# A change to a kernel

A Trainium2 kernel in raw Bass. Each change is traced through the code before it is run; then its result is given, and at the end why.

## The inputs

From the reference program:

~~~python
D_MODEL = 1024
BATCH = 1
SEQ = 1024
DEPTH = 1
GRID_W = 64
CTX_LEN = 256
D_MIX = D_MODEL
F_WIDTH = D_MIX // 4
N_FGROUPS = 4
FGROUP_DIM = F_WIDTH // N_FGROUPS
SSD_WIDTH = D_MIX - F_WIDTH
SSD_HEAD_DIM = 64
SSD_HEADS = SSD_WIDTH // SSD_HEAD_DIM
SSD_GROUPS = 4
HEADS_PER_GROUP = SSD_HEADS // SSD_GROUPS
D_STATE = 128
BC_WIDTH = SSD_GROUPS * D_STATE
CONV_DIM = SSD_WIDTH + 2 * BC_WIDTH
D_CONV = 7
CHUNK = 128
XBC_OFF = F_WIDTH + SSD_WIDTH
IN_WIDTH = XBC_OFF + CONV_DIM + 2 * SSD_HEADS
D_FF = -(-8 * D_MODEL // (3 * 256)) * 256
N_MOD = 6
EPS = 1e-6
DEPTH_2 = 2
N_MIXERS = 2
N_ATTN_LAYERS = (DEPTH_2 + 1) // 2
N_POOL_LAYERS = DEPTH_2 // 2
N_HEADS = 16
QK_NOPE_DIM = 64
QK_ROPE_DIM = 32
V_HEAD_DIM = 64
Q_LORA_RANK = 256
KV_LORA_RANK = 128
ROPE_THETA = 10000.0
Q_BLOCK = 128
POOL_WINDOWS = (2, 4, 8, 16)
N_POOL_GROUPS = 4
POOL_GROUP_DIM = D_MODEL // N_POOL_GROUPS
N_EXPERT_GROUPS = 8
EXPERTS_PER_GROUP = 8
TOP_K_IN_GROUP = 2
D_EXPERT = 256
LN_EPS = 1e-5
def setup_inputs(seed=0):
    out = dict(first_inputs(seed))
    for name, value in second_inputs(seed + 1).items():
        if name != "x":
            out[name + "_2"] = value
    return out
def setup_inputs(seed=0):
    import zlib
    import numpy as np
    out = dict(_drawn_inputs(seed))
    spreads = {}
    factors = {'ctx': 3.363,
     'b_ada': 2.746,
     'conv_b': 6.462,
     'd_skip': 7.714,
     'mla_q_norm_2': 8.0,
     'mla_kv_norm_2': 8.0,
     'pool_b_2': 3.255,
     'moe_b_grp_2': 21.82,
     'moe_b_exp_2': 24.087}
    for name, (base, spread) in spreads.items():
        noise = np.random.default_rng([zlib.crc32(name.encode()), seed]).standard_normal(out[name].shape)
        drawn = base * np.exp(spread * noise) if base else spread * noise
        out[name] = __import__('jax').numpy.asarray(drawn.astype(out[name].dtype))
    for name, factor in factors.items():
        out[name] = (out[name] * factor).astype(out[name].dtype)
    return out
~~~

## The kernel

This version passes the check below. Parts that the changes do not touch are left out, as marked.

~~~python
from contextlib import ExitStack
import numpy as np
import concourse.bass as bass
from concourse import mybir
F32 = mybir.dt.float32
F32R = mybir.dt.float32r
I32 = mybir.dt.int32
U32 = mybir.dt.uint32
BF16 = mybir.dt.bfloat16
ALU = mybir.AluOpType
ACT = mybir.ActivationFunctionType
AX = mybir.AxisListType
ds = bass.ds
P = 128
L = 1024
D = 1024
LC = 256
NT = L // P
NTC = LC // P
KD = D // P
NMOD = 6
FW = 256
SW = 768
# ... lines 24 to 27 left out
CONV = 1792
NCV = CONV // P
# ... lines 30 to 40 left out
AH = 16
# ... lines 42 to 45 left out
DE = 256
# ... lines 47 to 108 left out
def modulation(nc, K, A):
    NTT = NT + NTC
    with ExitStack() as ctx:
        def sb(n, s, d=F32):
            return ctx.enter_context(nc.sbuf_tensor("ada_" + n, s, d))
# ... lines 114 to 128 left out
        with nc.Block() as block:
            @block.sync
            def _(sp):
                sp.dma_start(K.cst[:, :], A["consts"]).then_inc(small, 16)
                at = 0
                for name, n in vecs:
                    v = A[name]
                    flat = v if len(v.shape) == 1 else v.rearrange("a n -> (a n)")
                    sp.dma_start(rows[at:at + n, :], flat.rearrange("(a p) -> a p", p=P)).then_inc(small, 16)
                    at += n
                sp.dma_start(rows[at:at + KD, :], A["ln_g_2"][0, 1].rearrange("(a p) -> a p", p=P)).then_inc(small, 16)
# ... lines 140 to 168 left out
            def _(act):
                act.wait_ge(cols_ok, 1)
                act.activation(K.cT[:, :], K.cols[:, 0:16], ACT.Silu).then_inc(silu_ok, 1)
# ... lines 172 to 181 left out
            def _(dve):
                dve.wait_ge(rows_t, 1)
                dve.tensor_copy(K.cols[:, :], K.ps[7][:, 0:NCOL]).then_inc(cols_ok, 1)
# ... lines 185 to 202 left out
def rms_to_feature_major(nc, K, tag, src, norm, jobs, store=None, split=None, ahead=None, sums=None):
# ... lines 204 to 207 left out
    with ExitStack() as ctx:
# ... lines 209 to 217 left out
        with nc.Block() as block:
# ... lines 219 to 244 left out
            def _(dve):
# ... lines 246 to 254 left out
                for g, (k, t0, t, n, dst, A_, B_) in enumerate(groups):
                    if split:
                        dve.wait_ge(s_hi, g + 1)
                        cols = slice(t * P, (t + n) * P)
                        dve.tensor_tensor(split[1][:, k, cols], full[g % 4][:, :], split[0][:, k, cols].bitcast(F32), ALU.subtract).then_inc(s_lo, 1)
# ... lines 260 to 282 left out
def projection_weights(K):
    flat = K.XF[:, :, :].rearrange("p a b -> p (a b)")
    K.wz = flat[:, 0:6 * L].rearrange("p (k n) -> p k n", k=KD)
    K.wu = flat[:, 6 * L:8 * L].rearrange("p (k n) -> p k n", k=KD)
    K.late = [flat[:, 10 * L:12 * L], flat[:, 12 * L:14 * L]]
    K.z_in, K.u_in, K.dt_in, K.g_in = (K.sem("pj_" + n) for n in ("z_in", "u_in", "dt_in", "g_in"))
def load_projection_weights(sp, K, A):
    w_dram = A["w_in"][0].rearrange("(k p) n -> p k n", p=P)
    sp.dma_start(K.wdt[:, :, :], w_dram[:, :, DT0:INW]).then_inc(K.dt_in, 16)
    for h in range(2):
        ks = slice(4 * h, 4 * h + 4)
        sp.dma_start(K.wz[:, ks, :], w_dram[:, ks, FW:FW + SW]).then_inc(K.z_in, 16)
    sp.dma_start(K.wu, w_dram[:, :, 0:FW]).then_inc(K.u_in, 16)
def projections(nc, K, A):
    w_dram = A["w_in"][0].rearrange("(k p) n -> p k n", p=P)
    XF, XFc, HT, HTc, ZT = K.XF, K.XFc, K.HT, K.HTc, K.ZT
    V = XF[:, 10:14, :].rearrange("p a b -> p (a b)").rearrange("p (t n) -> p t n", n=512)
    HH, HHc, HL, HLc = K.HH, K.HHc, K.HL, K.HLc
    ps = K.ps
    wz, wu, wdt = K.wz, K.wu, K.wdt[:, :, :]
    uT = XF[:, 8:10, :]
    NCTX = 5
# ... lines 305 to 322 stand in the diff
        mm = [K.sem(f"pj_mm{s}") for s in range(2)]
        padded = [K.sem(f"pj_padded{s}") for s in range(2)]
        convd = [K.sem(f"pj_conv{s}") for s in range(2)]
        silud = [K.sem(f"pj_silu{s}") for s in range(2)]
        zero = K.sem("pj_zero")
        mod, bada = (acc[s][:, :, :].rearrange("p r n -> p (r n)") for s in range(2))
        b_in, l_mm, l_ev, l_tr, l_br, l_bv = (K.sem("pj_l" + n) for n in ("bin", "mm", "ev", "tr", "br", "bv"))
        l_in = [K.sem(f"pj_lin{s}") for s in range(2)]
        modT, l_ok, one = sb("modT", [P, 16]), K.sem("pj_lok"), sb("one", [P, P])
        ident = K.cst[:, C_ID:C_ID + P]
        GATES = [(K.G1, 0, 1, 0, 6), (K.G1, 1, 1, 1, 7), (K.G2, 0, 2, 2, 6), (K.G2, 1, 2, 3, 7)]
# ... lines 334 to 339 stand in the diff
                sp.dma_start(K.dskip[:, :], A["d_skip"].to_broadcast([P, NH])).then_inc(s_in, 16)
                for j in range(4):
                    for r in range(2):
                        at = 2048 * (r + 1) + 512 * j
                        sp.dma_start(bada[32 * j:32 * j + 1, r * 512:(r + 1) * 512], A["b_ada"][:, at:at + 512]).then_inc(b_in, 16)
                for n in range(2 * KD):
                    r, k = n // KD, n % KD
# ... lines 347 to 356 stand in the diff
                    for s in range(2):
                        sp.wait_ge(c_lo, i * 2 + (s - 1))
                        sp.dma_start(wbuf[:, s], w_dram[:, :, ds(FW + SW + i * 2 * P + s * P, P)]).then_inc(w_in[s], 16)
            @block.tensor
            def _(pe):
                for s in range(2):
# ... lines 363 to 386 stand in the diff
                        last.then_inc(dt_tr, 1)
                    if t == 4:
                        pe.wait_ge(dt_ok, 1)
                    for n in (2 * t, 2 * t + 1):
                        r, k = n // KD, n % KD
                        pe.wait_ge(l_in[n % 2], 16 * (n // 2 + 1))
                        for j in range(4):
# ... lines 394 to 406 stand in the diff
                    r, j, i = q // 8, (q // 4 + 2) % 4, q % 4
                    last = pe.transpose(ps[4 + q // 4][:, i:i + 1], mod[32 * j:32 * j + 1, r * 512 + i * P:r * 512 + (i + 1) * P],
                                        ident[32 * j:32 * j + 1, 32 * j:32 * j + 1])
                last.then_inc(l_tr, 1)
                pe.wait_ge(zero, 1)
                pe.wait_ge(l_ok, 4)
                for n, (G, h, r, j, bank) in enumerate(GATES):
                    if n >= 2:
                        pe.wait_ge(l_bv, n - 1)
                    pe.matmul(ps[bank][:, :], one[32 * j:32 * j + 1, :], mod[32 * j:32 * j + 1, (r - 1) * 512:r * 512],
                              start=True, stop=True).then_inc(l_br, 1)
                pe.wait_ge(u_ev, 4)
                for t in range(NT):
                    if t >= 2:
                        pe.wait_ge(v_ev, t - 1)
                    for m in range(2):
# ... lines 423 to 429 stand in the diff
                        pe.wait_ge(padded[s], i + base + 1)
                        for k in range(KD):
                            for w, high, n in ((w_hi, True, 0), (w_hi, False, 1), (w_lo, True, 2)):
                                for h in range(2):
                                    x = HH[h][:, k, :] if high else HL[:, k, h * 512:(h + 1) * 512]
                                    last = pe.matmul(ps[3 * s + h][:, :], w[s][:, k, :], x, start=k == 0 and n == 0, stop=k == KD - 1 and n == 2)
                                if with_ctx:
                                    x = HHc[:, k, :] if high else HLc[:, k, :]
                                    last = pe.matmul(ps[3 * s + 2][:, 0:LC], w[s][:, k, :], x, start=k == 0 and n == 0, stop=k == KD - 1 and n == 2)
                        last.then_inc(mm[s], 1)
                with pe.Fori(0, NCTX) as i:
                    pair(i, 0, True)
                with pe.Fori(0, NCV // 2 - NCTX) as i:
# ... lines 443 to 473 stand in the diff
                def padded_rows(i, base, s, with_ctx):
                    act.wait_ge(mm[s], i + (base + 2))
                    act.wait_ge(convd[s], i + (base + 1))
                    for h in range(2):
                        last = act.activation(pad[s][:, 8 * h:8 * h + 8, HALF:HALF + ROW],
                                              ps[3 * s + h][:, :].rearrange("p (r n) -> p r n", n=ROW), ACT.Copy)
                    if with_ctx:
                        last = act.activation(padc[s][:, HALF:HALF + LC], ps[3 * s + 2][:, 0:LC], ACT.Copy)
                    last.then_inc(padded[s], 1)
                def next_weights(i, base, s):
                    act.wait_ge(w_in[s], i * 16 + (16 * base + 32))
                    act.activation(w_hi[s][:, :, :], wbuf[:, s, :, :], ACT.Copy).then_inc(c_hi, 1)
                def silu(i, base, s, with_ctx):
                    act.wait_ge(convd[s], i + (base + 2))
                    last = act.activation(XF[:, ds(i * 2 + (2 * base + s), 1), :], acc[s][:, :, :].rearrange("p (o r) n -> p o (r n)", o=1), ACT.Silu)
                    if with_ctx:
                        last = act.activation(XFc[:, ds(i * 2 + (2 * base + s), 1), :], accc[s][:, :].rearrange("p (o n) -> p o n", o=1), ACT.Silu)
# ... lines 491 to 503 left out
                act.wait_ge(v_out, 16)
                for n in range(NCTX, NCV // 2):
                    for s in range(2):
                        padded_rows(0, n, s, False)
                        if n < NCV // 2 - 1:
                            next_weights(0, n, s)
                        silu(0, n - 1 + s, 1 - s, n == NCTX and s == 0)
                silu(0, NCV // 2 - 1, 1, False)
# ... lines 512 to 558 stand in the diff
                dve.wait_ge(l_ok, 4)
                dve.tensor_copy(K.B2[:, :], modT[:, 0:8])
                dve.scalar_tensor_tensor(out=K.A2[:, :], in0=modT[:, 8:16], scalar=1.0, in1=K.cols[:, 24:32], op0=ALU.add, op1=ALU.mult)
                dve.wait_ge(K.g_in, 32)
# ... lines 563 to 569 stand in the diff
                def pair(i, base, with_ctx, more=True):
                    for s in range(2):
                        m = (i + base) * 2 + s
                        dve.wait_ge(padded[s], i + base + 2)
                        dve.wait_ge(silud[s], i + base + 1)
                        for tap in range(TAPS):
                            w = cw[:, ds(m, 1), tap]
                            if tap == 0:
                                last = dve.tensor_scalar(acc[s][:, :, :], pad[s][:, :, 0:ROW], w, cb[:, ds(m, 1)], ALU.mult, ALU.add)
                                if with_ctx:
                                    last = dve.tensor_scalar(accc[s][:, :], padc[s][:, 0:LC], w, cb[:, ds(m, 1)], ALU.mult, ALU.add)
                            else:
                                last = dve.scalar_tensor_tensor(out=acc[s][:, :, :], in0=pad[s][:, :, tap:tap + ROW], scalar=w,
# ... lines 583 to 586 left out
                            if tap == 2 and more:
                                dve.wait_ge(c_hi, i * 2 + (2 * base + s + 3))
                                dve.tensor_tensor(w_lo[s][:, :, :], wbuf[:, s, :, :], w_hi[s][:, :, :].bitcast(F32), ALU.subtract).then_inc(c_lo, 1)
# ... lines 590 to 596 left out
def ssd(nc, K, A):
    XF, XFc, TOK, ps, cst = K.XF, K.XFc, K.TOK, K.ps, K.cst
    Y = XF[:, 0:6, :].rearrange("p a b -> p (a b)").rearrange("p (t n) -> p t n", n=SW)
    K.Y = Y
    ident = cst[:, C_ID:C_ID + P]
    xfc = XFc[:, :, :].rearrange("p a b -> p (a b)")
    NTT = NT + NTC
# ... lines 604 to 610 left out
    with ExitStack() as ctx:
        def sb(n, s, d=F32):
            return ctx.enter_context(nc.sbuf_tensor("sd_" + n, s, d))
# ... lines 614 to 632 left out
        K.v_back, K.z_back = K.sem("sd_vback"), K.sem("sd_zback")
        with nc.Block() as block:
            @block.sync
            def _(sp):
                sp.dma_start(K.V, K.vrow).then_inc(K.v_back, 16)
                sp.dma_start(K.ZT, K.zrow).then_inc(K.z_back, 16)
            @block.tensor
            def _(pe):
# ... lines 641 to 691 left out
                pe.wait_ge(one, 1)
# ... lines 693 to 732 left out
            def _(pool):
                pool.memset(ones[:, :], 1.0).then_inc(one, 1)
# ... lines 735 to 738 left out
                pool.wait_ge(ev_a, NTC)
                pool.wait_ge(ev_v, NTC)
# ... lines 741 to 762 left out
            def _(dve):
# ... lines 764 to 786 left out
                dve.tensor_tensor(W[:, :, :], Eend[:, :, :], cs[:, :, :], ALU.subtract).then_inc(ready, 1)
                dve.wait_ge(pre_a, 3)
                dve.tensor_tensor(W[:, :, :], W[:, :, :], dt[:, :, :], ALU.mult).then_inc(ready, 1)
                def stage_a(u):
                    d, t = units[u]
                    for b in range(4):
# ... lines 793 to 797 left out
                        else:
                            h = 4 * (b - 1)
                            dve.tensor_tensor(E[u % 2][:, h:h + 4, :], ps[n % 2][:, :].rearrange("p (g q) -> p g q", q=P),
                                              cs[:, t, d * NH + h:d * NH + h + 4].unsqueeze(2).to_broadcast([P, 4, P]), ALU.subtract).then_inc(a_v, 1)
# ... lines 802 to 842 left out
def mixer_output(nc, K, A):
    Y, ZT, V, HT, X, ps = K.Y, K.ZT, K.V, K.HT, K.X, K.ps
# ... lines 845 to 847 left out
    with ExitStack() as ctx:
        def sb(n, s, d=F32):
            return ctx.enter_context(nc.sbuf_tensor("mo_" + n, s, d))
# ... lines 851 to 859 left out
        with nc.Block() as block:
# ... lines 861 to 904 left out
            def _(act):
# ... lines 906 to 912 left out
                for n in range(4):
                    act.activation(HT[:, n // 2, (n % 2) * 512:(n % 2) * 512 + 512], ps[n][:, :], ACT.Copy).then_inc(f_ev, 1)
                for g in range(0, 2 * NJ, 2):
                    act.wait_ge(tr, g + 1)
                    act.activation(HT[:, 2 + g // 2, 0:512], ps[4 + g % 4][:, :], ACT.Identity,
                                   scale=K.cols[:, COL_GSSD + g // 2:COL_GSSD + g // 2 + 1], bias=0.0).then_inc(eva, 1)
# ... lines 919 to 930 left out
            def _(dve):
                dve.wait_ge(K.z_back, 16)
                for t in range(NT):
                    dve.tensor_tensor(Y[:, t, :], Y[:, t, :], ZT[:, t, :], ALU.mult).then_inc(gat, 1)
# ... lines 935 to 941 left out
                for g in range(1, 2 * NJ, 2):
                    dve.wait_ge(tr, g + 1)
                    dve.tensor_scalar(HT[:, 2 + g // 2, 512:1024], ps[4 + g % 4][:, :],
                                      K.cols[:, COL_GSSD + g // 2:COL_GSSD + g // 2 + 1], None, ALU.mult).then_inc(evv, 1)
# ... lines 946 to 963 left out
def load_gate_up(sp, A, w_raw, w_in, i, s, free=None):
# ... lines 965 to 969 left out
def gate_up(nc, K, A, HH, HL, w_raw, w_in, mid, d_raw, d_in):
    ps = K.ps
    UNITS = 2 * KF
    wd_dram = A["w_down"][0].rearrange("(f p) n -> p f n", p=P)
    with ExitStack() as ctx:
        def sb(n, s, d=F32):
            return ctx.enter_context(nc.sbuf_tensor("gu_" + n, s, d))
        w_hi = [sb(f"hi{j}", [P, KD, P], F32R) for j in range(2)]
        w_lo = [sb(f"lo{j}", [P, KD, P], F32R) for j in range(2)]
        u_hi, u_lo, u_mm = (K.sem("gu_" + n) for n in ("uhi", "ulo", "umm"))
        gate = [K.sem(f"gu_gate{s}") for s in range(2)]
        up = [K.sem(f"gu_up{s}") for s in range(2)]
        with nc.Block() as block:
# ... lines 983 to 991 left out
            def _(pe):
                pe.sem_inc(u_mm, 2)
                with pe.Fori(0, KF // 2) as i:
                    for s in range(2):
                        for j in range(2):
                            pe.wait_ge(u_lo, i * 4 + (2 * s + j + 3))
                            if j == 0:
                                pe.wait_ge(gate[s], i + 1)
# ... lines 1000 to 1005 left out
                            last.then_inc(u_mm, 1)
            @block.scalar
            def _(act):
                for s in range(2):
                    act.sem_inc(gate[s], 1)
                def split(i, s, j):
                    act.wait_ge(w_in[j], i * 32 + (16 * s + 16))
                    act.wait_ge(u_mm, i * 4 + (2 * s + j + 1))
                    act.activation(w_hi[j][:, :, :], w_raw[j][:, :, :], ACT.Copy).then_inc(u_hi, 1)
                def tile(i, s, more=True):
                    if more:
                        split(i + s, 1 - s, 0)
                    act.wait_ge(u_mm, i * 4 + (2 * s + 3))
                    for h in range(2):
                        last = act.activation(mid[:, ds(i * 2 + s, 1), h * 512:(h + 1) * 512], ps[4 * s + h][:, :].unsqueeze(1), ACT.Silu)
                    last.then_inc(gate[s], 1)
# ... lines 1022 to 1031 left out
            def _(dve):
                for s in range(2):
                    dve.sem_inc(up[s], 1)
                dve.sem_inc(u_lo, 2)
                def split(i, s, j):
                    dve.wait_ge(u_hi, i * 4 + (2 * s + j + 1))
                    dve.tensor_tensor(w_lo[j][:, :, :], w_raw[j][:, :, :], w_hi[j][:, :, :].bitcast(F32), ALU.subtract).then_inc(u_lo, 1)
                def tile(i, s, more=True):
                    if more:
                        split(i + s, 1 - s, 0)
                    dve.wait_ge(gate[s], i + 2)
                    dve.wait_ge(u_mm, i * 4 + (2 * s + 4))
# ... lines 1044 to 1056 left out
def down(nc, K, A, mid, d_raw, d_in):
    ps, X = K.ps, K.X
    GRP, HALFL = 4, 512
    wd_dram = A["w_down"][0].rearrange("(f p) n -> p f n", p=P)
    with ExitStack() as ctx:
        def sb(n, s, d=F32):
            return ctx.enter_context(nc.sbuf_tensor("dn_" + n, s, d))
# ... lines 1064 to 1072 left out
        def steps(eng, body, q, first, last):
            def one(f, i, s):
# ... lines 1075 to 1084 left out
        with nc.Block() as block:
# ... lines 1086 to 1094 left out
            def _(pe):
                pe.sem_inc(prod, 4)
# ... lines 1097 to 1110 left out
            def _(act):
                def split(q, f, n, slot, occ):
# ... lines 1113 to 1115 left out
                    act.activation(mh[slot][:, :, :], mid[:, ds(f, 1), q * HALFL:(q + 1) * HALFL], ACT.Copy).then_inc(d_hi, 1)
                def square_sums(q):
                    act.wait_ge(prod, KF * (q + 1) + 4)
                    for t in range(q * GRP, (q + 1) * GRP):
# ... lines 1120 to 1122 left out
                        act.sem_inc(sq, 1)
# ... lines 1124 to 1131 left out
            def _(dve):
                def split(q, f, n, slot, occ):
                    dve.wait_ge(d_hi, n + 1)
                    dve.tensor_tensor(dl[slot][:, :], d_raw[slot][:, 0, :], dh[slot][:, :].bitcast(F32), ALU.subtract)
                    dve.tensor_tensor(ml[slot][:, :, :], mid[:, ds(f, 1), q * HALFL:(q + 1) * HALFL], mh[slot][:, :, :].bitcast(F32), ALU.subtract).then_inc(d_lo, 1)
# ... lines 1137 to 1162 left out
def first_block(nc, K, A, lasting):
    with ExitStack() as ctx, ExitStack() as x_ctx, ExitStack() as h_ctx, ExitStack() as mid_ctx:
        def right(stack, n, s, d=F32):
            return stack.enter_context(nc.sbuf_tensor(n, s, d, side="right"))
        K.x_ss = right(ctx, "x_ss", [P, NT])
        K.G1, K.G2 = right(ctx, "G1", [P, D]), right(ctx, "G2", [P, D])
        with ExitStack() as under:
            high = right(under, "x1r", [P, 10 * D], F32R)
        half = high[:, 0:KD * 512], high[:, NT * SW:NT * SW + KD * 512]
        K.HH = [h.rearrange("p (k n) -> p k n", k=KD) for h in half]
        K.HHc = high[:, KD * 512:KD * 512 + KD * LC].rearrange("p (k n) -> p k n", k=KD)
        xreg = right(x_ctx, "x1", [P, 10 * D])
        K.XC = xreg[:, :].rearrange("p (t n) -> p t n", n=D)
        K.X = K.XC[:, 0:NT, :]
        K.ZT = xreg[:, 0:NT * SW].rearrange("p (t n) -> p t n", n=SW)
        K.V = xreg[:, NT * SW:NT * SW + NT * 512].rearrange("p (t n) -> p t n", n=512)
        with ExitStack() as under:
            low = right(under, "h1r", [P, 10 * D], F32R)
        K.HL = low[:, 0:KD * L].rearrange("p (k t) -> p k t", t=L)
        K.HLc = low[:, KD * L:KD * L + KD * LC].rearrange("p (k t) -> p k t", t=LC)
        hreg = right(h_ctx, "h1", [P, 10 * D])
        K.HT = hreg[:, 0:KD * L].rearrange("p (k t) -> p k t", t=L)
        K.HTc = hreg[:, KD * L:KD * L + KD * LC].rearrange("p (k t) -> p k t", t=LC)
        K.TOK = hreg[:, :].rearrange("p (t n) -> p t n", n=SW + 512)
        K.hraw = hreg[:, :]
# ... lines 1188 to 1193 stand in the diff
            projection_weights(K)
            modulation(nc, K, A)
            rms_to_feature_major(nc, K, "pre", None, K.XC, [(0, NT, K.HT, K.A1, K.B1), (NT, NTC, K.HTc, K.A1c, K.B1c)])
            projections(nc, K, A)
            K.clear()
# ... lines 1199 to 1201 left out
        with ExitStack() as h_split:
            HH, HL = (h_split.enter_context(nc.sbuf_tensor(n, [P, KD, L], F32R)) for n in ("h_hi", "h_lo"))
            w_raw = [h_split.enter_context(nc.sbuf_tensor(f"gu_raw{j}", [P, KD, P], F32)) for j in range(2)]
            w_in = [K.sem(f"gu_w{j}") for j in range(2)]
            with nc.sbuf_tensor("ffn_norm", [P, NT, D], F32) as xn:
                rms_to_feature_major(nc, K, "ffn", K.X, xn, [(0, NT, None, K.A2, K.B2)], store=K.xrow, split=(HH, HL), sums=K.x_ss,
                                     ahead=lambda sp: load_gate_up(sp, A, w_raw, w_in, 0, 0))
            x_ctx.close()
            mid = right(mid_ctx, "mid", [P, KF, L])
            d_raw = [right(mid_ctx, f"draw{s}", [P, 1, D])[:, :, :] for s in range(4)]
            d_in = [K.sem(f"dn_in{s}") for s in range(4)]
            gate_up(nc, K, A, HH, HL, w_raw, w_in, mid, d_raw, d_in)
        K.X = lasting.enter_context(nc.sbuf_tensor("x2", [P, NT, D], F32))[:, :, :]
        down(nc, K, A, mid, d_raw, d_in)
def latents(nc, K, A):
    X, HT, ps, cst = K.X, K.HT, K.ps, K.cst
# ... lines 1218 to 1221 left out
    with ExitStack() as ctx:
        def sb(n, s, d=F32):
            return ctx.enter_context(nc.sbuf_tensor("la_" + n, s, d))
# ... lines 1225 to 1233 left out
        (w_in, p_in, pr, tr0, ev0, mm, ev, sq, var, rt, rc, nm, rope, sins, tr, eva, evv, vmm, ve, one) = (K.sem("la_" + n) for n in (
# ... lines 1235 to 1238 left out
        with nc.Block() as block:
# ... lines 1240 to 1283 left out
            def _(act):
                for n in range(2 * NT):
                    t, h = n // 2, n % 2
                    act.wait_ge(tr0, n + 1)
                    act.activation(HT[:, 4 * h:4 * h + 4, t * P:(t + 1) * P], ps[n % 4][:, :].rearrange("p (k q) -> p k q", q=P), ACT.Copy).then_inc(ev0, 1)
# ... lines 1289 to 1291 left out
                for t in range(NT):
                    act.wait_ge(mm, t + 1)
                    act.activation(lat[:, t, :], ps[4 + t % 2][:, 0:LAT], ACT.Copy).then_inc(ev, 1)
# ... lines 1295 to 1302 left out
                for n in range(0, NS, 2):
# ... lines 1304 to 1308 left out
                    elif f == 3:
                        act.activation(K.KT[0][0][64:P, 0:512], ps[n % 4][64:P, :], ACT.Copy).then_inc(eva, 1)
                    elif f == 5:
                        act.activation(K.KT[0][1][0:64, 0:512], ps[n % 4][0:64, :], ACT.Copy).then_inc(eva, 1)
                    else:
                        act.activation(K.CS[(f - 4) // 2][:, 0:512], ps[n % 4][:, :], ACT.Copy).then_inc(eva, 1)
                for n in range(2 * NT):
                    act.wait_ge(vmm, n + 1)
                    act.activation(K.VV[:, n // 2, (n % 2) * 512:(n % 2) * 512 + 512], ps[4 + n % 4][:, :], ACT.Copy).then_inc(ve, 1)
            @block.gpsimd
            def _(pool):
# ... lines 1320 to 1322 left out
                last.then_inc(one, 1)
            @block.vector
            def _(dve):
# ... lines 1326 to 1351 left out
                dve.wait_ge(one, 1)
# ... lines 1353 to 1374 left out
                for n in range(1, NS, 2):
                    dve.wait_ge(tr, n + 1)
                    f = n // 2
                    if f < 3:
                        dst = K.CQ[:, f, 512:1024] if f < 2 else K.CKV[:, 512:1024]
                        c = COL_QN + f if f < 2 else COL_KVN
                        dve.tensor_scalar(dst, ps[n % 4][:, :], K.cols[:, c:c + 1], None, ALU.mult).then_inc(evv, 1)
# ... lines 1382 to 1400 left out
def attention(nc, K, A):
    ps, cst = K.ps, K.cst
    ident = cst[:, C_ID:C_ID + P]
    OF = K.HT
    TURNS_ = attention_turns()
    at = {turn: n for n, turn in enumerate(TURNS_)}
    with ExitStack() as ctx:
        def sb(n, s, d=F32):
            return ctx.enter_context(nc.sbuf_tensor("at_" + n, s, d))
# ... lines 1410 to 1412 left out
        zero = sb("zero", [P, 2, 16])
# ... lines 1414 to 1426 left out
        def high(m):
            return sum(1 for n in range(m) if PAIR_ITEMS[n % NI][1] >= 4)
        def turned(m):
            return m + high(m)
        last_of_group = {15: 0, 7: 1}
        with nc.Block() as block:
            @block.sync
            def _(sp):
                for p in range(HEAD_PAIRS):
                    if p >= 2:
                        sp.wait_ge(item, at["q", p - 2, 1] + 1)
# ... lines 1438 to 1642 left out
def attention_output(nc, K, A, R):
    OF, X, ps, HT = K.HT, K.X, K.ps, K.VV
    ident = K.cst[:, C_ID:C_ID + P]
    NR = 8 + NE
    with ExitStack() as ctx:
        def sb(n, s, d=F32):
            return ctx.enter_context(nc.sbuf_tensor("ao_" + n, s, d))
# ... lines 1650 to 1654 left out
        (mm, done, gb_in, wr_in, var, root, rstd, normed, bd, turned, copied, lg, stored) = (K.sem("ao_" + n) for n in (
            "mm", "done", "gb_in", "wr_in", "var", "root", "rstd", "normed", "bd", "turned", "copied", "lg", "stored"))
        with nc.Block() as block:
# ... lines 1658 to 1672 left out
            def _(pe):
# ... lines 1674 to 1681 left out
                def logits(t):
# ... lines 1683 to 1685 left out
                    bank, at = R.place[t]
# ... lines 1687 to 1753 left out
def mla(nc, K, A):
    with ExitStack() as ctx:
        def sb(n, s, d=F32):
            return ctx.enter_context(nc.sbuf_tensor("mla_" + n, s, d))
        K.CQ, K.CKV = sb("CQ", [P, 2, L]), sb("CKV", [P, L])
        K.KT = [[sb(f"KT{s}{w}", [P, L]) for w in range(2)] for s in range(2)]
        K.CS = [sb(f"CS{w}", [P, L]) for w in range(2)]
        K.VV = sb("VV", [P, NT, D])
        K.wo_in = K.sem("mla_wo_in", lasting=True)
        with nc.sbuf_tensor("mla_WKV", [P, AH, P], F32) as K.WKV:
            latents(nc, K, A)
        K.WO = sb("WO", [P, KD, D])
        attention(nc, K, A)
        K.clear()
        K.routing = R = routing_buffers(nc, K, "ro0_", (6, 7, 0), ((0, 4), (4, NT - 1), (NT - 1, NT)))
# ... lines 1769 to 1781 left out
def routing_buffers(nc, K, tag, banks, calls):
    R = Memory()
# ... lines 1784 to 1786 left out
    def sb(n, s, d=F32):
        return R.ctx.enter_context(nc.sbuf_tensor(tag + n, s, d, side="right"))
# ... lines 1789 to 1802 left out
def choose_experts(dve, K, R, a, b):
# ... lines 1804 to 1806 left out
    bank, at = R.place[a]
# ... lines 1808 to 1842 left out
def routing(nc, K, A, layer, tag, R):
    ps, cst = K.ps, K.cst
    br, xe, r_, Ak, AS = R.br, R.xe, R.r_, R.Ak, R.AS
    with ExitStack() as ctx:
        def sb(n, s, d=F32):
            return ctx.enter_context(nc.sbuf_tensor(tag + n, s, d))
# ... lines 1849 to 1857 left out
        one, before = sb("one", [P, P], BF16), sb("before", [P, P], BF16)
# ... lines 1859 to 2027 left out
def ranked_experts(nc, K, A, layer, tag, ctx, E):
    ps, cst = K.ps, K.cst
    ident = cst[:, C_ID:C_ID + P]
    hr, ring = K.hreg, K.ring
    NW, NG, NY = len(TURNS), 4, 4
# ... lines 2033 to 2035 left out
    turned = [sum((n + 1) // 2 for n in passes[:x]) for x in range(NW)]
# ... lines 2037 to 2045 left out
    def sb(n, s, d=F32):
        return ctx.enter_context(nc.sbuf_tensor(tag + n, s, d))
# ... lines 2048 to 2095 left out
    def tensor(pe):
# ... lines 2097 to 2127 left out
        def turn_h(x):
# ... lines 2129 to 2132 left out
            for i in range(passes[x]):
                for k in range(2):
                    at = (i % 2) * DE + k * P
# ... lines 2136 to 2219 left out
    ps, cst = K.ps, K.cst
# ... lines 2221 to 2237 left out
        def wait(eng, sem, b, n, least=0):
# ... lines 2239 to 2397 left out
def moe(nc, K, A, layer, R, after):
    with ExitStack() as ctx:
        def sb(n, s, d=F32):
            return ctx.enter_context(nc.sbuf_tensor(f"moe{layer}_" + n, s, d))
        K.weights = sb("ring", [P, RING - 1, GROUPS, PIECE])
        flat = K.weights[:, :, :, :].rearrange("p r j n -> p (r j n)")
        x_home = K.X[:, :, :].rearrange("p t n -> p (t n)").rearrange("p (j n) -> p j n", n=PIECE)
        K.ring = [K.weights[:, s] for s in range(RING - 1)] + [x_home]
        K.g_in = [K.sem(f"moe{layer}_g{s}") for s in range(RING)]
# ... lines 2407 to 2410 left out
        K.WE = [w.rearrange("p (g n) -> p g n", n=PIECE) for w in raw]
        K.W13 = [w[:, 0:KD * 2 * DE].rearrange("p (k j n) -> p k j n", k=KD, j=2) for w in raw]
        K.W2 = [w[:, KD * 2 * DE:].rearrange("p (k n) -> p k n", k=2) for w in raw]
# ... lines 2414 to 2441 left out
def between_experts(nc, K, A, R, ctx, E):
    ps = K.ps
# ... lines 2444 to 2447 left out
    def sb(n, s, d=F32):
        return ctx.enter_context(nc.sbuf_tensor("be_" + n, s, d))
# ... lines 2450 to 2466 left out
     added, root2, scale2, norm2, out, turned, copied, lg, stored) = (K.sem("be_" + n) for n in (
        "mix_in", "band_in", "row_in", "gb_in", "wr_in", "ready", "ones", "gated", "summed", "root1", "scale1", "norm1", "scaled",
        "pooled", "pm_ok", "mixed", "added", "root2", "scale2", "norm2", "out", "turned", "copied", "lg", "stored"))
# ... lines 2470 to 2574 left out
        for first, last in R.calls:
            dve.wait_ge(lg, last)
            choose_experts(dve, K, R, first, last)
    def scalar(act):
        def gate(t):
# ... lines 2580 to 2632 left out
    def tensor(pe):
        def pooling(t):
# ... lines 2635 to 2639 left out
            for k in range(KD):
                g, cols = k // 2, slice(k * P, (k + 1) * P)
                at = ps[k // 4][:, (k % 4) * P:(k % 4 + 1) * P]
# ... lines 2643 to 2668 left out
        def logits(t):
# ... lines 2670 to 2672 left out
            bank, at = R.place[t]
# ... lines 2674 to 2686 left out
def final_norm(nc, K, A, ctx, E):
    X, ps = K.X, K.ps
    def sb(n, s, d=F32):
        return ctx.enter_context(nc.sbuf_tensor("fn_" + n, s, d))
# ... lines 2691 to 2749 left out
    def scalar(act):
        def gate(t):
# ... lines 2752 to 2767 left out
def second_block(nc, K, A, lasting):
    K.yrow = nc.dram_tensor("yrow", [2 * L, D], F32).ap()
    K.clear()
    K.hreg = lasting.enter_context(nc.sbuf_tensor("hreg", [P, 9 * D], F32))[:, :]
    K.HT = K.hreg[:, 0:KD * L].rearrange("p (k t) -> p k t", t=L)
    with ExitStack() as ctx:
        def sb(n, s, d=F32):
            return ctx.enter_context(nc.sbuf_tensor(n, s, d))
        K.GT = sb("GT", [P, 2, NT])
        K.EO, K.ORD = sb("EO", [1, OVER + 1], I32), sb("ORD", [1, NE], I32)
        K.SIDX, K.GIDX = sb("SIDX", [P, NB], I32), sb("GIDX", [P, NB], I32)
# ... lines 2779 to 2791 left out
    def sem(name, lasting=False):
        s = nc.alloc_semaphore(name=name)
        if not lasting:
            held.append(s)
        return s
# ... lines 2797 to 2801 left out
def build(nc, A):
    with ExitStack() as ctx:
        def sb(n, s, d=F32):
            return ctx.enter_context(nc.sbuf_tensor(n, s, d))
        K = Memory()
        K.sem, K.clear = semaphore_pool(nc)
        K.psum = ctx.enter_context(nc.psum_tensor("psum", [P, 8, 512], F32))
        K.ps = [K.psum[:, i, :] for i in range(8)]
        K.cst = sb("cst", [P, C_W])
        K.cols = sb("cols", [P, NCOL])
        K.A1, K.B1, K.A1c, K.B1c, K.A2, K.B2 = (sb(n, [P, KD]) for n in ("A1", "B1", "A1c", "B1c", "A2", "B2"))
        K.xrow = nc.dram_tensor("xrow", [L, D], F32).ap()
        K.zrow, K.vrow = nc.dram_tensor("zrow", [P, NT, SW], F32).ap(), nc.dram_tensor("vrow", [P, NT, 512], F32).ap()
# ... lines 2815 to 2842 left out
~~~

## The check

Each version is built for the chip and then run in the instruction-level simulator with its race detector on. The run must end, and the outputs must be finite and agree with the reference within bounds. A version can fail by a data race, a semaphore race, a deadlock, NaN or inf, wrong values, a read of memory that it has not written, or a refusal by the build. The simulator fills memory that was never written with NaN and refuses most reads of bytes that still belong to an earlier tile. The race detector takes semaphore waits and drains, with what follows from them, as order. Queue order serves between TensorE's matmuls and transposes, except in the row-tile case below; on another engine it does not order a compute instruction's write after an earlier compute instruction's read, whatever the distance. It also counts as data races, when nothing orders them, two engines on one PSUM bank and 32-partition quadrant, reads included; two matmuls from different row tiles of one tiling mode into one bank and quadrant; and two Pool instructions in which different Q7 cores both read or both write the same 16 partitions, the cores being counted from each operand's start partition. A wait on an engine's compute instruction covers its earlier compute instructions. Most reads of SBUF or PSUM bytes last written under another tensor's name are refused, padding included.

## Change 1, to the kernel above

~~~diff
--- before.py
+++ after.py
@@ -305,18 +305,29 @@
     with ExitStack() as ctx:
         def sb(n, s, d=F32):
             return ctx.enter_context(nc.sbuf_tensor("pj_" + n, s, d))
+        with nc.sbuf_tensor("pj_zh1", [P, KD, 256], F32R) as under:
+            zh1 = under
         wbuf = sb("w", [P, 2, KD, P])
-        with nc.sbuf_tensor("pj_dT", [P, 3 * P], F32) as turned:
-            dT = turned[:, :]
+        with nc.sbuf_tensor("pj_zh0", [P, KD, 512], F32R) as under:
+            zh = [under, zh1]
+        with nc.sbuf_tensor("pj_uh", [P, KD, 256], F32R) as under:
+            uh = under
+        zl = K.XL[:, 0:6 * L].rearrange("p (k n) -> p k n", k=KD)
+        ul = K.XL[:, 6 * L:8 * L].rearrange("p (k n) -> p k n", k=KD)
+        Z = [(0, 512), (512, 256)]
         w_lo, w_hi = ([sb(f"{n}{i}", [P, KD, P], F32R) for i in range(2)] for n in ("wlo", "whi"))
-        z_out, v_out, h_hi, h_lo, c_hi, c_lo = (K.sem("pj_" + n) for n in ("zout", "vout", "hhi", "hlo", "chi", "clo"))
+        v_out, c_hi, c_lo, dt_k, h_hi, h_lo, g_hi, g_lo = (K.sem("pj_" + n) for n in ("vout", "chi", "clo", "dtk", "hhi", "hlo", "ghi", "glo"))
+        z_out = [K.sem(f"pj_zout{s}") for s in range(2)]
         cw = sb("cw", [P, NCV, TAPS])
         cb = K.cols[:, COL_CB:COL_CB + NCV]
         RW = ROW + 2 * HALF
         pad = [sb(f"pad{s}", [P, L // ROW, RW]) for s in range(2)]
         padc = [sb(f"padc{s}", [P, LC + 2 * HALF]) for s in range(2)]
         acc = [sb(f"acc{s}", [P, L // ROW, ROW]) for s in range(2)]
+        with nc.sbuf_tensor("pj_dT", [P, 3 * P], F32) as turned:
+            dT = turned[:, :]
         accc = [sb(f"accc{s}", [P, LC]) for s in range(2)]
+        gate = [pad[s][:, :, :].rearrange("p r n -> p (r n)") for s in range(2)]
         z_in, u_in, s_in = K.z_in, K.u_in, K.sem("pj_s_in")
         w_in = [K.sem(f"pj_w{s}") for s in range(2)]
         dt_mm, dt_ev, dt_zero, dt_tr, dt_ok, z_mm, z_ev, u_mm, u_ev, v_mm, v_ev = (K.sem("pj_" + n) for n in ("dtmm", "dtev", "dtzero", "dttr", "dtok", "zmm", "zev", "umm", "uev", "vmm", "vev"))
@@ -334,6 +345,10 @@
         with nc.Block() as block:
             @block.sync
             def _(sp):
+                def store_gate(n):
+                    c, w = Z[n // NT]
+                    sp.wait_ge(z_ev, n + 1)
+                    sp.dma_start(K.zrow[:, n % NT, c:c + w], gate[n % 2][:, 0:w]).then_inc(z_out[n % 2], 16)
                 sp.dma_start(cw[:, :, :], A["conv_w"][0].rearrange("(m p) t -> p m t", p=P)).then_inc(s_in, 16)
                 sp.dma_start(K.dtb[:, :], A["dt_bias"].rearrange("a d n -> a (d n)").to_broadcast([P, 24])).then_inc(s_in, 16)
                 sp.dma_start(K.alog[:, :], A["a_log"].rearrange("a d n -> a (d n)").to_broadcast([P, 24])).then_inc(s_in, 16)
@@ -347,10 +362,14 @@
                     if n >= 2:
                         sp.wait_ge(l_mm, n - 1)
                     sp.dma_start(K.late[n % 2], A["w_ada"][0][k * P:(k + 1) * P, 2048 * (r + 1):2048 * (r + 2)]).then_inc(l_in[n % 2], 16)
+                    if n >= 3 and n % 2 == 1:
+                        store_gate(n // 2 - 1)
+                store_gate(NT - 1)
+                sp.wait_ge(z_mm, 2 * NT)
                 for s in range(2):
                     sp.dma_start(wbuf[:, s], w_dram[:, :, FW + SW + s * P:FW + SW + (s + 1) * P]).then_inc(w_in[s], 16)
-                sp.wait_ge(z_ev, NT)
-                sp.dma_start(K.zrow, ZT).then_inc(z_out, 16)
+                for n in range(NT, 2 * NT):
+                    store_gate(n)
                 sp.wait_ge(v_ev, NT)
                 sp.dma_start(K.vrow, V).then_inc(v_out, 16)
                 with sp.Fori(1, NCV // 2) as i:
@@ -363,24 +382,31 @@
                     pe.sem_inc(mm[s], 1)
                 pe.wait_ge(K.dt_in, 16)
                 for k in range(KD):
+                    for j in range(NTC):
+                        pe.matmul(ps[5][32 * j:32 * j + 24, 0:P], wdt[:, k, :], HTc[:, k, j * P:(j + 1) * P],
+                                  start=k == 0, stop=k == KD - 1)
                     for j in range(4):
-                        pe.matmul(ps[4][32 * j:32 * j + 24, 0:2 * P], wdt[:, k, :], HT[:, k, 2 * j * P:(2 * j + 2) * P],
-                                  start=k == 0, stop=k == KD - 1)
-                for k in range(KD):
-                    for j in range(NTC):
-                        last = pe.matmul(ps[5][32 * j:32 * j + 24, 0:P], wdt[:, k, :], HTc[:, k, j * P:(j + 1) * P],
+                        last = pe.matmul(ps[4][32 * j:32 * j + 24, 0:2 * P], wdt[:, k, :], HT[:, k, 2 * j * P:(2 * j + 2) * P],
                                          start=k == 0, stop=k == KD - 1)
-                last.then_inc(dt_mm, 1)
-                pe.wait_ge(z_in, 32)
+                    last.then_inc(dt_k, 1)
+                def gate_product(c, t):
+                    n, (at, w) = c * NT + t, Z[c]
+                    if n >= 4:
+                        pe.wait_ge(z_ev, n - 3)
+                    if t == 4:
+                        pe.wait_ge(h_lo, 2 * KD)
+                    for k in range(KD):
+                        if n == 0:
+                            pe.wait_ge(h_lo, k + 1)
+                            pe.wait_ge(g_lo, k + 1)
+                        high = HH[t // 4][:, k, (t % 4) * P:(t % 4 + 1) * P]
+                        low = HL[:, k, t * P:(t + 1) * P]
+                        for x, y, z in ((high, zh[c][:, k, :], 0), (high, zl[:, k, at:at + w], 1), (low, zh[c][:, k, :], 2)):
+                            last = pe.matmul(ps[n % 4][:, 0:w], x, y, start=k == 0 and z == 0, stop=k == KD - 1 and z == 2)
+                    last.then_inc(z_mm, 1)
                 for t in range(NT):
-                    if t >= 2:
-                        pe.wait_ge(z_ev, t - 1)
-                    for h, n in ((0, 512), (1, 256)):
-                        for k in range(KD):
-                            last = pe.matmul(ps[2 * (t % 2) + h][:, 0:n], HT[:, k, t * P:(t + 1) * P],
-                                             wz[:, k, h * 512:h * 512 + n], start=k == 0, stop=k == KD - 1)
-                    last.then_inc(z_mm, 1)
-                    if t == 0:
+                    gate_product(0, t)
+                    if t == 2:
                         pe.wait_ge(dt_ev, 1)
                         for u in range(3):
                             last = pe.transpose(ps[6][:, u * P:(u + 1) * P], dT[:, u * P:(u + 1) * P], ident)
@@ -394,13 +420,18 @@
                             last = pe.matmul(ps[7 - r][32 * j:32 * j + 1, :], K.cT[:, k:k + 1], K.late[n % 2][:, j * 512:(j + 1) * 512],
                                              start=k == 0, stop=k == KD - 1)
                         last.then_inc(l_mm, 1)
-                pe.wait_ge(u_in, 16)
-                pe.wait_ge(z_ev, NT)
+                pe.wait_ge(g_lo, KD + 1)
+                for t in range(NT):
+                    gate_product(1, t)
+                pe.wait_ge(g_lo, KD + 2)
+                pe.wait_ge(z_ev, 2 * NT)
                 for m in range(2):
+                    cols = slice(m * P, (m + 1) * P)
                     for h in range(2):
                         for k in range(KD):
-                            last = pe.matmul(ps[2 * m + h][:, :], wu[:, k, m * P:(m + 1) * P], HT[:, k, h * 512:(h + 1) * 512],
-                                             start=k == 0, stop=k == KD - 1)
+                            high, low = HH[h][:, k, :], HL[:, k, h * 512:(h + 1) * 512]
+                            for x, y, z in ((uh[:, k, cols], high, 0), (uh[:, k, cols], low, 1), (ul[:, k, cols], high, 2)):
+                                last = pe.matmul(ps[2 * m + h][:, :], x, y, start=k == 0 and z == 0, stop=k == KD - 1 and z == 2)
                         last.then_inc(u_mm, 1)
                 pe.wait_ge(l_ev, 8)
                 for q in range(16):
@@ -423,7 +454,7 @@
                         last = pe.matmul(ps[4 + t % 2][:, m * 256:(m + 1) * 256], uT[:, m, t * P:(t + 1) * P],
                                          K.cst[:, C_CB:C_CB + 256], start=True, stop=True)
                     last.then_inc(v_mm, 1)
-                pe.wait_ge(h_lo, 3)
+                pe.wait_ge(h_lo, 2 * KD + 1)
                 def pair(i, base, with_ctx):
                     for s in range(2):
                         pe.wait_ge(c_lo, i * 2 + (2 * base + s + 1))
@@ -443,31 +474,39 @@
                     pair(i, NCTX, False)
             @block.scalar
             def _(act):
-                for t in range(NT):
-                    act.wait_ge(z_mm, t + 1)
-                    act.activation(ZT[:, t, 0:512], ps[2 * (t % 2)][:, :], ACT.Silu)
-                    act.activation(ZT[:, t, 512:768], ps[2 * (t % 2) + 1][:, 0:256], ACT.Silu).then_inc(z_ev, 1)
+                def silu_gate(n):
+                    w = Z[n // NT][1]
+                    act.wait_ge(z_mm, n + 1)
+                    if n >= 2:
+                        act.wait_ge(z_out[n % 2], 16 * (n // 2))
+                    act.activation(gate[n % 2][:, 0:w], ps[n % 4][:, 0:w], ACT.Silu).then_inc(z_ev, 1)
                 def split_weights(m):
                     act.wait_ge(w_in[m % 2], 16)
                     act.activation(w_hi[m % 2][:, :, :], wbuf[:, m % 2, :, :], ACT.Copy).then_inc(c_hi, 1)
-                def split_inputs(n):
-                    if n == 0:
-                        act.wait_ge(z_out, 16)
-                    for k in range(KD):
-                        hi, x = ((HHc[:, k, :], HTc[:, k, :]), (HH[0][:, k, :], HT[:, k, 0:512]), (HH[1][:, k, :], HT[:, k, 512:1024]))[n]
-                        last = act.activation(hi, x, ACT.Copy)
-                    last.then_inc(h_hi, 1)
+                act.wait_ge(z_in, 32)
+                for k in range(KD):
+                    act.activation(HH[0][:, k, :], HT[:, k, 0:512], ACT.Copy).then_inc(h_hi, 1)
+                    act.activation(zh[0][:, k, :], wz[:, k, 0:512], ACT.Copy).then_inc(g_hi, 1)
+                for k in range(KD):
+                    act.activation(HH[1][:, k, :], HT[:, k, 512:1024], ACT.Copy).then_inc(h_hi, 1)
+                act.activation(HHc, HTc, ACT.Copy).then_inc(h_hi, 1)
+                act.activation(zh[1][:, :, :], wz[:, :, 512:768], ACT.Copy).then_inc(g_hi, 1)
+                for n in range(NT):
+                    silu_gate(n)
+                act.wait_ge(u_in, 16)
+                act.activation(uh[:, :, :], wu, ACT.Copy).then_inc(g_hi, 1)
+                for n in range(NT, 2 * NT):
+                    silu_gate(n)
                 split_weights(0)
-                split_weights(1)
                 for n in range(4):
                     act.wait_ge(u_mm, n + 1)
                     act.activation(uT[:, n // 2, (n % 2) * 512:(n % 2) * 512 + 512], ps[n][:, :], ACT.Copy).then_inc(u_ev, 1)
-                    if n < 3:
-                        split_inputs(n)
+                    if n == 0:
+                        split_weights(1)
                 for t in range(NT):
                     act.wait_ge(v_mm, t + 1)
                     act.activation(V[:, t, :], ps[4 + t % 2][:, :], ACT.Copy).then_inc(v_ev, 1)
-                act.wait_ge(zero, 1)
+                act.wait_ge(zero, 2)
                 act.wait_ge(v_ev, NT)
                 for s in range(2):
                     act.sem_inc(padded[s], 1)
@@ -512,47 +551,50 @@
             @block.gpsimd
             def _(pool):
                 pool.memset(dT, 0.0).then_inc(dt_zero, 1)
+                pool.memset(one[:, :], 1.0).then_inc(zero, 1)
                 for s in range(2):
+                    pool.wait_ge(z_out[s], 16 * NT)
                     pool.memset(pad[s][:, :, :], 0.0)
                     last = pool.memset(padc[s][:, :], 0.0)
-                pool.memset(one[:, :], 1.0)
-                pool.drain()
-                pool.sem_inc(zero, 1)
+                last.then_inc(zero, 1)
             @block.vector
             def _(dve):
+                def low_inputs(h, k):
+                    dve.wait_ge(h_hi, h * KD + k + 1)
+                    dve.wait_ge(dt_k, k + 1)
+                    cols = slice(h * 512, (h + 1) * 512)
+                    dve.tensor_tensor(HL[:, k, cols], HT[:, k, cols], HH[h][:, k, :].bitcast(F32), ALU.subtract).then_inc(h_lo, 1)
                 dve.wait_ge(s_in, 16 * 4)
+                for k in range(KD):
+                    low_inputs(0, k)
+                    dve.wait_ge(g_hi, k + 1)
+                    dve.tensor_tensor(zl[:, k, 0:512], wz[:, k, 0:512], zh[0][:, k, :].bitcast(F32), ALU.subtract).then_inc(g_lo, 1)
                 dve.wait_ge(dt_zero, 1)
-                dve.wait_ge(dt_mm, 1)
+                dve.wait_ge(dt_k, KD)
                 for j in range(4):
                     q = slice(32 * j, 32 * j + 24)
                     last = dve.tensor_copy(dT[q, 0:2 * P], ps[4][q, 0:2 * P])
                     if j < NTC:
                         last = dve.tensor_copy(dT[q, 2 * P:3 * P], ps[5][q, 0:P])
                 last.then_inc(dt_ev, 1)
+                for k in range(KD):
+                    low_inputs(1, k)
                 dve.wait_ge(dt_tr, 1)
                 turned = ps[6][:, 0:3 * P].rearrange("p (u j n) -> p j u n", u=3, j=4)
                 dve.tensor_copy(K.dtr[:, NT:NT + NTC, :], turned[:, 0:NTC, 2, 0:24])
                 dve.tensor_copy(K.dtr[:, 0:NT, :].rearrange("p (j u) n -> p j u n", u=2), turned[:, :, 0:2, 0:24]).then_inc(dt_ok, 1)
+                dve.wait_ge(h_hi, 2 * KD + 1)
+                dve.tensor_tensor(HLc, HTc, HHc.bitcast(F32), ALU.subtract).then_inc(h_lo, 1)
+                dve.wait_ge(g_hi, KD + 1)
+                dve.tensor_tensor(zl[:, :, 512:768], wz[:, :, 512:768], zh[1][:, :, :].bitcast(F32), ALU.subtract).then_inc(g_lo, 1)
                 dve.wait_ge(b_in, 16 * 8)
                 for r in range(2):
                     dve.wait_ge(l_mm, KD * (r + 1))
                     for j in range(4):
                         q, cols = slice(32 * j, 32 * j + 1), slice(r * 512, (r + 1) * 512)
                         dve.tensor_tensor(mod[q, cols], ps[7 - r][q, :], bada[q, cols], ALU.add).then_inc(l_ev, 1)
-                def split_inputs(n):
-                    dve.wait_ge(h_hi, n + 1)
-                    if n > 0:
-                        dve.wait_ge(u_mm, n + 2)
-                    for k in range(KD):
-                        hi, x, lo = ((HHc[:, k, :], HTc[:, k, :], HLc[:, k, :]), (HH[0][:, k, :], HT[:, k, 0:512], HL[:, k, 0:512]),
-                                     (HH[1][:, k, :], HT[:, k, 512:1024], HL[:, k, 512:1024]))[n]
-                        last = dve.tensor_tensor(lo, x, hi.bitcast(F32), ALU.subtract)
-                    last.then_inc(h_lo, 1)
-                for m in range(2):
-                    dve.wait_ge(c_hi, m + 1)
-                    dve.tensor_tensor(w_lo[m][:, :, :], wbuf[:, m, :, :], w_hi[m][:, :, :].bitcast(F32), ALU.subtract).then_inc(c_lo, 1)
-                split_inputs(0)
-                split_inputs(1)
+                dve.wait_ge(g_hi, KD + 2)
+                dve.tensor_tensor(ul, wu, uh[:, :, :].bitcast(F32), ALU.subtract).then_inc(g_lo, 1)
                 dve.wait_ge(l_tr, 1)
                 for b in range(4):
                     dve.tensor_copy(modT[:, 4 * b:4 * b + 4], ps[4 + b][:, 0:4]).then_inc(l_ok, 1)
@@ -563,7 +605,10 @@
                 for n, (G, h, r, j, bank) in enumerate(GATES):
                     dve.wait_ge(l_br, n + 1)
                     dve.tensor_tensor(G[:, h * 512:(h + 1) * 512], ps[bank][:, :], G[:, h * 512:(h + 1) * 512], ALU.mult).then_inc(l_bv, 1)
-                split_inputs(2)
+                dve.wait_ge(u_mm, 4)
+                for m in range(2):
+                    dve.wait_ge(c_hi, m + 1)
+                    dve.tensor_tensor(w_lo[m][:, :, :], wbuf[:, m, :, :], w_hi[m][:, :, :].bitcast(F32), ALU.subtract).then_inc(c_lo, 1)
                 for s in range(2):
                     dve.sem_inc(convd[s], 1)
                     dve.sem_inc(silud[s], 1)
@@ -1188,6 +1233,8 @@
         with ExitStack() as ssd_ctx:
             def sb2(n, s, d=F32):
                 return ssd_ctx.enter_context(nc.sbuf_tensor(n, s, d))
+            with nc.sbuf_tensor("XFr", [P, NCV, L], F32R) as under:
+                K.XL = under[:, :, :].rearrange("p a b -> p (a b)")
             K.XF, K.XFc = sb2("XF", [P, NCV, L]), sb2("XFc", [P, 10, LC])
             K.dtr, K.dtb, K.alog, K.dskip = sb2("dtr", [P, NT + NTC, 24]), sb2("dtb", [P, 24]), sb2("alog", [P, 24]), sb2("dskip", [P, NH])
             K.wdt, K.cT = sb2("wdt", [P, KD, 24]), sb2("cT", [P, 16])
~~~

### Trace

1. The hunks in order.
 - Buffers: zh1 [P,8,256] under `wbuf`; zh0 [P,8,512] and uh [P,8,256] under w_lo/w_hi; zl, ul as F32R views of XF rows 0..7; dT moved under accc; `gate` views of pad; z_out becomes two semaphores; dt_k, g_hi, g_lo are new.
 - SP: `store_gate(n)`, an added `wait_ge(z_mm, 2*NT)`, then the wbuf loads, then the stores of n=8..15.
 - PE: dt products merged per k; 16 split gate products in banks n%4; split u products in banks 0-3; h_lo target 17.
 - ScalarE: splits first, then `silu_gate`, uh, weight splits; `zero` target 2.
 - Pool: pad memsets after z_out[s]=128; drain removed.
 - VectorE: low halves written in place, dt copies between them; w_lo moved to the end.
 - first_block: XFr under XF.

2. Overlays. zh1 and wbuf are both 2048 words per partition. zh0 is 4096 words, as are two w_lo plus two w_hi; uh covers w_lo only. Does uh destroy zh0 too early? ScalarE writes uh after `silu_gate(7)`, which waits z_mm 8, so products 0..7 are finished. w_lo over uh follows `dve.wait_ge(u_mm, 4)`. wbuf over zh1 follows z_mm 16. w_hi[0] over the second half of zh0 comes after z_mm 16 as well. All are closed. Each name is written before its own reads.

3. In-place low halves. `zl[:, k, 0:512]` overwrites wz columns 0..511 after g_hi k+1, so the ScalarE read is done. Columns 512..767 keep XF's name until zh1 has been copied and g_hi reaches 9. HL over HT: `low_inputs` waits both h_hi h*8+k+1 and dt_k k+1, and the dt products of k read every HT column before that dt_k. HLc waits h_hi 17 and follows `wait_ge(dt_k, KD)`. Counts: h_hi 8+8+1=17, h_lo the same; g_hi 8+1+1=10, g_lo the same. These agree with KD+1, KD+2 and 2*KD+1.

4. PSUM. dt groups lie in banks 4 and 5, each j in its own quadrant, so interleaved starts do not clear another group's bits (the Trainium skill's PSUM page gives the zero region as bank by written quadrants). VectorE copies them after dt_k 8. The transposes into bank 6 come at t=2, and the modulation products reach bank 6 at n=8, t=4, after `pe.wait_ge(dt_ok, 1)`. Gate product n reuses bank n%4 after z_ev n-3, the evacuation of n-4. No conflict appears.

5. dT under accc: 384 words against 512. The transposes finish before dt_tr, which VectorE awaits long before the first convolution. Closed.

6. Pool. `one` raises zero to 1, and the last padc memset raises it to 2. PE needs only 1, ScalarE 2. Per-instruction completion on Pool requires all eight cores, and a wait covers earlier instructions by the check's rule. z_out[s] gets eight stores of 16, which is 128 = 16*NT. The totals match, provided every store is issued.

7. First trips of the gate ring. Two slots: silu 0 and 1 need no store. `act.wait_ge(z_out[n % 2], 16 * (n // 2))` makes silu 2 need store 0. SP issues store 0 after late load 3, whose wait is l_mm 2, met by t=0's two modulation products. Silu 3 needs store 1, issued after load 5, whose wait is l_mm 4, met at t=1. Could PE block the loads? At t=4 PE wants z_ev 1, h_lo 16 and dt_ok. VectorE gives dt_ev and then the h=1 halves before it waits dt_tr; PE issues the transposes at t=2. No cycle.

8. Middle. Load 15 waits l_mm 14, met at t=6. Store 6 waits z_ev 7; silu 6 needs z_out[0] = 48 from stores 0, 2, 4. Store 6 follows, then `store_gate(NT - 1)` waits z_ev 8; silu 7 needs z_out[1] = 48 from stores 1, 3, 5. After store 7, z_out[0] = 64 and z_out[1] = 64. The first pass is live.

9. Second pass. PE passes g_lo 9 and runs n=8 with z_ev 5, up to n=11 with z_ev 8. Silu 8 needs z_out[0] 64: present. Silu 9 needs z_out[1] 64: present. z_ev becomes 10. n=12 needs z_ev 9 and n=13 needs z_ev 10, so z_mm reaches 14.

10. Can silu 10 run? It waits z_out[0] >= 16*5 = 80, so it needs store 8. SP stands at `sp.wait_ge(z_mm, 2 * NT)`, target 16, and store 8 lies behind it in SP's program. z_mm 15 needs `gate_product(1, 6)`, n=14, which waits z_ev 11, the increment of silu 10. That closes a ring: ScalarE waits for SP's store 8, SP waits for z_mm 16, PE waits for z_ev 11 from ScalarE. The values freeze at z_out[0]=64, z_mm=14, z_ev=10.

11. Can another printed line free it? z_out is incremented only inside `store_gate`; Pool merely waits for 128. z_mm comes only from gate_product, and z_ev only from silu_gate. uh's copy and its g_hi increment precede silu 8, so they do not matter. Four PSUM banks and two gate slots let PE get through n=13 and no farther; z_mm 16 would require silu 11. The ring does not depend on timing.

12. Earlier faults. Operand dtypes in the split products are F32R on both sides, written as F32R by ScalarE or VectorE. Gate views of 512 words fit pad: 16 rows of more than 64 words. Each z_out[s] has one DMA in flight, because the next silu in the slot waits for the previous store. At the u products, h_lo 17 and z_ev 16 would hold the needed order, but they are never reached.

13. Weighing. No race or refusal was found ahead of the ring in steps 9 and 10, and that ring is certain on every schedule. The forecast is a hang in the second gate pass, with SP, PE and ScalarE waiting on each other and Pool and VectorE stalled behind them.

Verdict before the run: it deadlocks (chance of passing: 3 in 100).

### Result

The version deadlocked.

~~~text
DeadlockException: Deadlock detected!
simulate(): machine quiescent with 51 timeline(s) still parked — deadlock:
  core 0 I-1027: parked on SemWait { wait: SyncWait { sync_type: semaphore, id: 165, ant_name: Some("pj_zev"), wait_mode: sem_ge_imm, wait_value: Some(11), wait_reg: None }, receive_overhead_ns: 29 }
  core 0 I-1044: parked on DeviceAc
~~~

## Trying a fix

Step 10 already found the fault. The message's `pj_zev` wait value 11 is PE's `pe.wait_ge(z_ev, n - 3)` at n=14, and I-1027 is the parked PE wait. That increment needs `silu_gate(10)`, held at z_out[0] >= 80 by a store behind SP's z_mm 16. The second parked entry is cut off.

~~~diff
--- before.py
+++ after.py
@@ -366,9 +366,9 @@
                         store_gate(n // 2 - 1)
                 store_gate(NT - 1)
+                for n in range(NT, 2 * NT):
+                    store_gate(n)
                 sp.wait_ge(z_mm, 2 * NT)
                 for s in range(2):
                     sp.dma_start(wbuf[:, s], w_dram[:, :, FW + SW + s * P:FW + SW + (s + 1) * P]).then_inc(w_in[s], 16)
-                for n in range(NT, 2 * NT):
-                    store_gate(n)
                 sp.wait_ge(v_ev, NT)
                 sp.dma_start(K.vrow, V).then_inc(v_out, 16)
~~~

Each store now waits only for its own evacuation, so silu 10 receives z_out[0] = 80 from store 8, and the ring advances to z_ev 16. The kept z_mm wait still guards zh1 before `wbuf` is overwritten. ScalarE asks for w_in only after silu 15, so the later loads close no new cycle, and each z_out still totals 128. The remaining risk is a race or a wrong value in code that the hang hid, mainly in the overlays and the u products. Chance of passing: 82 in 100.

The patched version passed the check.

The run confirms that the gate ring completes and that the overlays, low halves and counts behind it pass; the patched version was not run on a chip. The patch cures the fault. It orders more than the fault needs: the `wbuf` loads now also follow `z_ev` 16 through `store_gate(15)`, so the kept `z_mm` wait adds no order. Stores 8 and 9 ahead of that wait would have sufficed.

## Why change 1 failed

The rule that decides the case is in the code: an engine's program cannot pass its own unmet wait, and no other engine can issue the stores behind it. Before the change, ScalarE wrote each tile to its own place in `ZT` and waited for no store, so `z_ev` could reach NT with the one store to `K.zrow` still unissued. The weight loads had no `z_mm` wait in front of them either. A chip would hang too; the Trainium skill's page on debugging hangs names unsatisfiable semaphore waits as a cause. That was not run.

The trace in hindsight. The forecast of a hang was right, and steps 9 and 10 decided it; their counts hold on a recount. One remark is misplaced: step 12 puts `h_lo` 17 at the u products, but `pe.wait_ge(h_lo, 2 * KD + 1)` stands after the v products, before the pairs. What stands before the u products is `g_lo` 10 and `z_ev` 16, with `h_lo` 16 already awaited at t=4 of the gate products. The verdict does not rest on it. Step 12's pad size uses `ROW`, whose definition is left out, though `8 * h:8 * h + 8` rows filled from a 512-word bank give 64. The failing run stops before the u products; the patched version's pass supports the closings of steps 2 to 6 on overlays, low halves, banks and Pool counts as far as the check reaches.

To carry over. When a ring of output slots is drained by an engine that also waits for a count from the producer, work out how far the producer gets on the slots and the drains issued before that wait; every drain that the producer needs to reach the awaited count must be issued before the wait.
